# Two-block modulated sequence network with pooling, attention, recurrent mixing and MLPs

A Trainium2 kernel in Tile, and a series of changes to it. Each change is traced through the code, then its result is given.

The residual `x` stays in SBUF as one tile with two blocks of 128 tokens by 1024 features, while SP streams weights into small rotating pools. Activation and Vector split each operand of `mm3` into a `hi` and a `lo` part, and `mm3` accumulates three matmuls of these parts in PSUM. The first section runs under `tc.manual_schedule`, so the listed engines keep the written order; after `inorder.__exit__` the scheduler orders the work, and data dependencies follow the written order in both. A `FirstHalf` object makes 512 columns of a modulation vector: `sums` builds `ac` from `kt` 0 to 5 on Activation, Pool and Vector, and `rows` or `cols` adds `kt` 6 and 7 and sums over partitions on PE. A tile takes its slot at its first write, and tiles of one tag do so in the written order.

## The inputs

The reference program's inputs, by name, type and shape:

~~~text
x: float32 [1, 256, 1024]
c: float32 [1, 1024]
rel_bias: float32 [32, 16]
w_mod: float32 [2, 1024, 6144]
b_mod: float32 [2, 6144]
norm_mix: float32 [2, 1024]
norm_mlp: float32 [2, 1024]
w_pool: float32 [1, 4, 256, 256]
pool_scale: float32 [1, 1024]
w_qkv: float32 [1, 1024, 3072]
w_o: float32 [1, 1024, 1024]
w_up: float32 [2, 1024, 4096]
w_down: float32 [2, 4096, 1024]
norm_final: float32 [1024]
meta_tokens_2: float32 [16, 1024]
attn_norm_w_2: float32 [1, 1024]
w_in_2: float32 [1, 1024, 3600]
conv_w_2: float32 [1, 4, 1536]
a_log_2: float32 [1, 4]
dt_bias_2: float32 [1, 4]
gdn_norm_w_2: float32 [1, 128]
fgate_b_2: float32 [1, 8]
w_out_2: float32 [1, 1024, 1024]
ffn_norm_w_2: float32 [1, 1024]
w_gate_2: float32 [1, 1024, 2816]
w_up_2: float32 [1, 1024, 2816]
w_down_2: float32 [1, 2816, 1024]
final_norm_w_2: float32 [1024]
~~~

## The kernel

This version passes the check below. Parts that the changes do not touch are left out, as marked.

~~~python
import numpy as np
import concourse.bacc as bacc
import concourse.bass as bass
import concourse.tile as tile
from concourse import mybir
from concourse.bass_utils import run_bass_kernel_spmd
F32 = mybir.dt.float32
F32R = mybir.dt.float32r
I32 = mybir.dt.int32
AF = mybir.ActivationFunctionType
ALU = mybir.AluOpType
AX = mybir.AxisListType
P = 128
D = 1024
KT = D // P
S = 256
NMETA = 16
T2 = NMETA + S
DFF = 4096
DFF2 = 2816
EPS = 1e-6
NEG = -1e30
POOL_WINDOWS = (2, 4, 8, 16)
PADW = 16
NH = 16
GH = 4
FH = 8
PIECE = 1024
RSQRT_MAGIC = 1597463007.0
T5_STARTS = [0, 1, 2, 3, 4, 5, 6, 7, 8, 9, 10, 11, 12, 13, 14, 15, 16, 21, 27, 35, 46, 59, 77, 99, 128, 166, 216]
B_BAND = 0
B_EDGE = 4 * 128
B_PREV = B_EDGE + 4 * PADW
B_N = B_PREV + 4 * PADW
M_LVL = 0
M_FMASK = 7 * 128
M_TRIU = M_FMASK + T2
M_GT = M_TRIU + 128
M_N = M_GT + 128
# ... lines 40 to 67 left out
V_B = 7
def alternate(*gens):
    gens = list(gens)
    while gens:
        for g in list(gens):
            try:
                next(g)
            except StopIteration:
                gens.remove(g)
                continue
            yield
def interleave(main, filler, ratio=1.0):
    owed = 0.0
    for _ in main:
        owed += ratio
        while owed >= 1.0:
            owed -= 1.0
            next(filler, None)
    for _ in filler:
        pass
def build(tc, a, out, dbg=None):
# ... lines 89 to 92 left out
    with ctx:
        const = ctx.enter_context(tc.tile_pool(name="const", bufs=1))
        wraw = ctx.enter_context(tc.tile_pool(name="wraw", bufs=3))
        wsp = ctx.enter_context(tc.tile_pool(name="wsp", bufs=5))
        big = ctx.enter_context(tc.tile_pool(name="big", bufs=9))
        work = ctx.enter_context(tc.tile_pool(name="work", bufs=2))
        pacc = ctx.enter_context(tc.tile_pool(name="pacc", bufs=4, space=bass.MemoryType.PSUM))
        pmm = ctx.enter_context(tc.tile_pool(name="pmm", bufs=2, space=bass.MemoryType.PSUM))
        ptp = ctx.enter_context(tc.tile_pool(name="ptp", bufs=2, space=bass.MemoryType.PSUM))
        dram = ctx.enter_context(tc.tile_pool(name="dram", bufs=1, space=bass.MemoryType.DRAM))
        def acc_tile(name):
            return pacc.tile([P, 512], F32, tag="acc", name=name)
        def mm_tile(name):
            return pmm.tile([P, 512], F32, tag="mm", name=name)
        def tp_tile(name):
            return ptp.tile([P, 512], F32, tag="tp", name=name)
        def big_tile(name, dt=F32, cols=2176):
            return big.tile([P, cols], dt, tag="big", name=name)
        def raw_piece(src, name):
            cols = src.shape[1]
            r = wraw.tile([P, 2048], F32, tag="raw", name=name)
            sp.dma_start(r[:, :cols], src)
            return r
        class Chunk:
            def __init__(self, src, name, raw=None):
                self.src, self.name = src, name
                self.pieces = {}
                self.raw = {}
                if raw is not None:
                    sp.dma_start(raw[2], src)
                    self.raw[0] = raw[2]
            def piece(self, i):
                if i not in self.pieces:
                    c0 = i // 2 * 2048
                    if c0 not in self.raw:
                        n = min(2048, self.src.shape[1] - c0)
                        self.raw[c0] = raw_piece(self.src[:, c0:c0 + n], f"{self.name}_r{c0}")
                    r = self.raw[c0][:, i % 2 * PIECE:(i % 2 + 1) * PIECE]
                    hi = wsp.tile([P, PIECE], F32R, tag="whi", name=f"{self.name}_h{i}")
                    lo = wsp.tile([P, PIECE], F32R, tag="wlo", name=f"{self.name}_l{i}")
                    act.activation(hi, r, AF.Copy)
                    vec.tensor_tensor(lo, r, hi.bitcast(F32), ALU.subtract)
                    self.pieces[i] = (hi, lo)
                return self.pieces[i]
            def __call__(self, c, n):
                hi, lo = self.piece(c // PIECE)
                o = c % PIECE
                return hi[:, o:o + n], lo[:, o:o + n]
        def split_chunk(src, name):
            return Chunk(src, name)
        def mm3(ps, l, r, first, last):
            pe.matmul(ps, l[0], r[0], start=first, stop=False)
            pe.matmul(ps, l[0], r[1], start=False, stop=False)
            pe.matmul(ps, l[1], r[0], start=False, stop=last)
        x = const.tile([P, 2, D], F32, name="x")
        vecs = const.tile([P, 15 * KT], F32, name="vecs")
        nvec = a["vecs"].shape[1]
        sp.dma_start(vecs[:, :nvec], a["vecs"])
        ident = const.tile([P, P], F32, name="ident")
# ... lines 152 to 154 left out
        ones = const.tile([P, P], F32, name="ones")
        pool.memset(ones, 1.0)
        def vcol(v):
            return vecs[:, v * KT:(v + 1) * KT]
        def rsqrt_col(v, n, name, rows=P):
            y = work.tile([P, n], F32, tag=f"rs_y{n}", name=f"{name}_y", bufs=4)
            h = work.tile([P, n], F32, tag=f"rs_h{n}", name=f"{name}_h", bufs=2)
            t = work.tile([P, n], F32, tag=f"rs_t{n}", name=f"{name}_t", bufs=2)
            y, h, t = y[:rows], h[:rows], t[:rows]
            vec.tensor_scalar(y.bitcast(I32), v.bitcast(I32), -0.5, RSQRT_MAGIC, ALU.mult, ALU.add)
            vec.tensor_scalar(h, v, -0.5, None, ALU.mult)
            for _ in range(3):
                if n == 1:
                    vec.scalar_tensor_tensor(t, y, y, h, ALU.mult, ALU.mult)
                else:
                    vec.tensor_tensor(t, y, y, ALU.mult)
                    vec.tensor_tensor(t, t, h, ALU.mult)
                vec.scalar_tensor_tensor(y, t, 1.5, y, ALU.add, ALU.mult)
            return y
        def square_sum(src, ss, n, name, rows=P):
            sq = work.tile([P, 512], F32, tag="sq", name=f"{name}_sq{n}", bufs=1)
            act.activation(sq[:rows], src, AF.Square, accum_out=ss[:rows, n:n + 1])
        def ss_tile(name):
            return work.tile([P, 2], F32, tag="ss", name=f"{name}_ss", bufs=4)
        def row_rstd(ss, name, rows=P):
            v = work.tile([P, 1], F32, tag="ssv", name=f"{name}_v", bufs=4)
            vec.tensor_scalar(v[:rows], ss[:rows, 0:1], ss[:rows, 1:2], D * EPS, ALU.add, ALU.add)
            return rsqrt_col(v[:rows], 1, name, rows)
        def normed(xs, ss, name, rows=P):
            y = row_rstd(ss, name, rows)
            xn = big_tile(f"{name}_xn")[:rows, :D]
            for n in range(2):
                c = slice(n * 512, (n + 1) * 512)
                vec.tensor_scalar(xn[:, c], xs[:, c], y, 32.0, ALU.mult, ALU.mult)
            return xn
        def sums_of(xs, name, rows=P):
            ss = ss_tile(name)
            for n in range(2):
                square_sum(xs[:, n * 512:(n + 1) * 512], ss, n, name, rows)
            return ss
        def transposed_h(xn, scale, shift, hi, lo, c0, name, rows=P):
            for g in range(2):
                tp = tp_tile(f"{name}_tp{g}")
                for k in range(4):
                    kt = 4 * g + k
                    pe.transpose(tp[:, k * P:k * P + rows], xn[:, kt * P:(kt + 1) * P], ident[:rows, :rows])
                modulated_group(tp, scale, shift, hi, lo, c0, g, name, rows)
        def modulated_group(tp, scale, shift, hi, lo, c0, g, name, rows=P):
            if shift is not None:
                hf = t2k(f"{name}_hf{g}").rearrange("p (k n) -> p k n", k=4)
            for k in range(4):
                kt = 4 * g + k
                src = tp[:, k * P:k * P + rows]
                h_ap = hi[:, kt, c0:c0 + rows]
                if shift is None:
                    act.activation(h_ap, src, AF.Copy, scale=scale[:, kt:kt + 1])
                    vec.scalar_tensor_tensor(lo[:, kt, c0:c0 + rows], src, scale[:, kt:kt + 1],
                                             h_ap.bitcast(F32), ALU.mult, ALU.subtract)
                else:
                    act.activation(h_ap, src, AF.Identity, bias=shift[:, kt:kt + 1], scale=scale[:, kt:kt + 1])
                    vec.tensor_scalar(hf[:, k, :rows], src, scale[:, kt:kt + 1], shift[:, kt:kt + 1],
                                      ALU.mult, ALU.add)
            if shift is not None:
                for k2 in range(0, 4, 2):
                    ks = slice(4 * g + k2, 4 * g + k2 + 2)
                    vec.tensor_tensor(lo[:, ks, c0:c0 + rows], hf[:, k2:k2 + 2, :rows],
                                      hi[:, ks, c0:c0 + rows].bitcast(F32), ALU.subtract)
        def hl_tiles(name, n):
            hi = big_tile(f"{name}_hi", F32R)[:, :KT * n].rearrange("p (k n) -> p k n", k=KT)
            lo = big_tile(f"{name}_lo", F32R)[:, :KT * n].rearrange("p (k n) -> p k n", k=KT)
            return hi, lo
        p1ctx = ExitStack()
        ctx.callback(p1ctx.close)
        p1 = p1ctx.enter_context(tc.tile_pool(name="p1", bufs=1))
        def t2k(name, bufs=8):
            return p1.tile([P, 512], F32, tag="t2k", name=name, bufs=bufs)
        cact = const.tile([P, KT], F32, name="cact")
        act.activation(cact, vcol(V_C), AF.Silu)
        modcol = [const.tile([P, 4 * KT], F32, name=f"modcol{i}") for i in range(2)]
        gates = {}
        COL_OF = {0: 0, 1: 1, 3: 2, 4: 3}
        def gate_tile(i, j):
            if (i, j) not in gates:
                gates[i, j] = p1.tile([P, D], F32, tag="gate", name=f"gate{i}{j}", bufs=2)
            return gates[i, j]
        def col_bias(i, s, hf, tp):
            j = COL_OF[s] * KT + hf * 4
            b0 = (V_B + i * 4 + COL_OF[s]) * KT + hf * 4
            dst = modcol[i][:, j:j + 4]
            vec.tensor_tensor(dst, tp[:, :4], vecs[:, b0:b0 + 4], ALU.add)
            if s in (1, 4):
                nv = (V_NMIX0, V_NMLP0, V_NMIX1, V_NMLP1)[2 * i + (s == 4)] * KT + hf * 4
                vec.scalar_tensor_tensor(dst, dst, 1.0, vecs[:, nv:nv + 4], ALU.add, ALU.mult)
        def mod_units(i, s):
            units = []
            for hf in range(2):
                st = {}
                def unit(q, hf=hf, st=st):
                    r = p1.tile([P, 2048], F32, tag="mraw", name=f"wm{i}{s}{hf}{q}", bufs=2)
                    sp.dma_start(r, a["w_mod"][i, s, hf, q])
                    if q == 0:
                        st["ac"] = t2k(f"macc{i}{s}{hf}")
                    ac = st["ac"]
                    for k in range(4):
                        kt = 4 * q + k
                        w = r[:, k * 512:(k + 1) * 512]
                        if kt == 0:
                            vec.tensor_scalar(ac, w, cact[:, kt:kt + 1], None, ALU.mult)
                        else:
                            vec.scalar_tensor_tensor(ac, w, cact[:, kt:kt + 1], ac, ALU.mult, ALU.add)
                    if q == 0:
                        return
                    tp = tp_tile(f"mps{i}{s}{hf}")
                    if s in COL_OF:
                        for k in range(4):
                            pe.matmul(tp[:, k:k + 1], ac[:, k * P:(k + 1) * P], ones[:, 0:1], start=True, stop=True)
                        col_bias(i, s, hf, tp)
                    else:
                        pe.matmul(tp, ones, ac, start=True, stop=True)
                        j = 0 if s == 2 else 1
                        brow = t2k(f"brow{i}{s}{hf}")
                        sp.dma_start(brow, a["b_gate"][i, j, hf * 512:(hf + 1) * 512].partition_broadcast(P))
                        vec.tensor_tensor(gate_tile(i, j)[:, hf * 512:(hf + 1) * 512], tp, brow, ALU.add)
                units += [lambda u=unit: u(0), lambda u=unit: u(1)]
            return units
        def add_to_x(ps, tok, n, gate, ss, name):
            xs = x[:, tok, n * 512:(n + 1) * 512]
            if callable(gate):
                gate = gate()
            if gate is None:
                vec.tensor_tensor(xs, ps, xs, ALU.add)
            else:
                tmp = t2k(f"{name}_t")
                vec.tensor_tensor(tmp, ps, gate[:, n * 512:(n + 1) * 512], ALU.mult)
                vec.tensor_tensor(xs, tmp, xs, ALU.add)
            if ss is not None:
                square_sum(xs, ss, n, name)
        inorder = tc.manual_schedule(engines={mybir.EngineType.SP, mybir.EngineType.DVE, mybir.EngineType.PE, mybir.EngineType.Activation,
                                              mybir.EngineType.Pool})
        inorder.__enter__()
        rows0 = big_tile("rows0")
        pool.memset(rows0[:2, :D], 1.0)
        sp.dma_start(rows0[:1, :2 * D], a["rows0"][:, :2 * D])
        rows1 = big_tile("rows1")
        sp.dma_start(rows1[:1, :2 * D], a["rows0"][:, 2 * D:4 * D])
        rows2 = big_tile("rows2")
        sp.dma_start(rows2[:1, :D], a["rows0"][:, 4 * D:])
        bands = big_tile("bands")[:, :B_N]
        sp.dma_start(bands, a["bands"])
        cbc = t2k("cbc")[:, :2 * P].rearrange("p (k n) -> p k n", k=2)
        halves = [slice(hf * 512, (hf + 1) * 512) for hf in range(2)]
        def first_tiles(where, name):
            if where == "split":
                return [wsp.tile([P, PIECE], F32, tag=f"w{g}", name=f"{name}{g}") for g in ("hi", "lo")]
            pl, n = {"raw": (wraw, 3), "mraw": (p1, 2)}[where]
            r = pl.tile([P, 2048], F32, tag=where, name=name, bufs=n)
            return [r[:, :PIECE], r[:, PIECE:], r]
        class FirstHalf:
            def __init__(self, s, hf, where):
                self.s, self.hf = s, hf
                self.ac = t2k(f"macc0{s}{hf}")
                self.ws = []
                for q in range(2):
                    rr = first_tiles(where[q], f"wm0{s}{hf}{q}")
                    src = a["w_mod"][0, s, hf, q]
                    if where[q] == "split":
                        for g in range(2):
                            sp.dma_start(rr[g], src[:, g * PIECE:(g + 1) * PIECE])
                    else:
                        sp.dma_start(rr[2], src)
                    self.ws += [rr[k // 2][:, k % 2 * 512:(k % 2 + 1) * 512] for k in range(4)]
            def sums(self):
                ac, ws = self.ac, self.ws
                act.activation(ac, ws[0], AF.Copy, scale=cact[:, 0:1])
                for kt in range(1, 3):
                    pr = t2k(f"mpr0{self.s}{self.hf}{kt}")
                    act.activation(pr, ws[kt], AF.Copy, scale=cact[:, kt:kt + 1])
                    pool.tensor_tensor(ac, ac, pr, ALU.add)
                for kt in range(3, KT - 2):
                    vec.scalar_tensor_tensor(ac, ws[kt], cact[:, kt:kt + 1], ac, ALU.mult, ALU.add)
            def rows(self, tp):
                n, src = {0: (1, rows1[:, :D]), 1: (2, rows0[:, :D]), 2: (1, rows1[:, D:2 * D])}[self.s]
                pe.matmul(tp, ones[:n], src[:n, halves[self.hf]], start=True, stop=False)
                for kt in range(KT - 2, KT):
                    pe.matmul(tp, cbc[:, kt - KT + 2], self.ws[kt], start=False, stop=False)
                pe.matmul(tp, ones, self.ac, start=False, stop=True)
            def cols(self, tp):
                for k in range(4):
                    c = slice(k * P, (k + 1) * P)
                    for kt in range(KT - 2, KT):
                        pe.matmul(tp[:, k:k + 1], self.ws[kt][:, c], cact[:, kt:kt + 1], start=kt == KT - 2, stop=False)
                    pe.matmul(tp[:, k:k + 1], self.ac[:, c], ones[:, 0:1], start=False, stop=True)
        def pair_rstd(ss, name):
            v = work.tile([P, 2], F32, tag="ssv2", name=f"{name}_v", bufs=2)
            for t in range(2):
                vec.tensor_scalar(v[:, t:t + 1], ss[t][:, 0:1], ss[t][:, 1:2], D * EPS, ALU.add, ALU.add)
            y = rsqrt_col(v, 2, name)
            vec.tensor_scalar(y, y, 32.0, None, ALU.mult)
            return y
        nwp = []
        for hf in range(2):
            nwp.append(mm_tile(f"nw{hf}"))
            pe.matmul(nwp[hf], ones[:1], rows0[:1, D + hf * 512:D + (hf + 1) * 512], start=True, stop=True)
        ss = [sums_of(x[:, t], f"n0{t}") for t in range(2)]
        for k in range(2):
            act.activation(cbc[:, k], ones, AF.Copy, scale=cact[:, KT - 2 + k:KT - 1 + k])
        y = pair_rstd(ss, "n0")
        h0 = [big_tile(f"h0{t}")[:, :D] for t in range(2)]
        for hf, c in enumerate(halves):
            for t in range(2):
                vec.scalar_tensor_tensor(h0[t][:, c], x[:, t, c], y[:, t:t + 1], nwp[hf], ALU.mult, ALU.mult)
        late = []
        for s, hf, where in ((1, 0, ("raw", "raw")), (1, 1, ("raw", "split")),
                             (0, 0, ("split", "split")), (0, 1, ("split", "split"))):
            half = FirstHalf(s, hf, where)
            half.sums()
            tp = acc_tile(f"mps0{s}{hf}")
            half.rows(tp)
            late.append((s, halves[hf], tp))
            if len(late) > 1:
                s, c, tp = late.pop(0)
                for t in range(2):
                    vec.tensor_tensor(h0[t][:, c], h0[t][:, c], tp, ALU.mult if s else ALU.add)
        wp = Chunk(a["w_pool"], "wpool", first_tiles("mraw", "wpool"))
        g1 = [FirstHalf(2, 0, ("mraw", "raw")), FirstHalf(2, 1, ("raw", "raw"))]
        g1[0].sums()
        s, c, tp = late.pop(0)
        for t in range(2):
            vec.tensor_tensor(h0[t][:, c], h0[t][:, c], tp, ALU.add)
        for hf, c in enumerate(halves):
            psr = mm_tile(f"psr{hf}")
            pe.matmul(psr, ones[:1], rows2[:1, c], start=True, stop=True)
            act.activation(gate_tile(0, 0)[:, c], psr, AF.Copy)
        phi, plo = hl_tiles("pool", S)
        for g in range(4):
            pk = (mm_tile, tp_tile)[g % 2](f"pk{g}")
            band = bands[:, B_BAND + g * P:B_BAND + (g + 1) * P]
            edge = bands[:, B_EDGE + g * PADW:B_EDGE + (g + 1) * PADW]
            prev = bands[96:, B_PREV + g * PADW:B_PREV + (g + 1) * PADW]
            for k in range(2):
                f0 = (2 * g + k) * P
                o = pk[:, k * S:(k + 1) * S]
                l0, l1 = (h0[t][:, f0:f0 + P] for t in range(2))
                pe.matmul(o[:, :PADW], l0, edge, start=True, stop=True)
                pe.matmul(o[:, PADW:P], l0, band[:, PADW:], start=True, stop=True)
                pe.matmul(o[:, P:], l1, band, start=True, stop=False)
                pe.matmul(o[:, P:P + PADW], l0[96:], prev, start=False, stop=True)
            ks = slice(2 * g, 2 * g + 2)
            pv = pk.rearrange("p (k n) -> p k n", k=2)
            act.activation(phi[:, ks], pv, AF.Copy)
            vec.tensor_tensor(plo[:, ks], pv, phi[:, ks].bitcast(F32), ALU.subtract)
            if g % 2:
                wp.piece(g // 2)
        g1p = [tp_tile(f"mps02{hf}") for hf in range(2)]
        g1[0].rows(g1p[0])
        g1[1].sums()
        half = FirstHalf(4, 0, ("split", "split"))
        half2 = FirstHalf(3, 0, ("split", "split"))
        ss = [ss_tile(f"pool{t}") for t in range(2)]
        accs = {}
        for n in range(2):
            for t in range(2):
                ts = slice(t * P, (t + 1) * P)
                ps = accs[t, n] = acc_tile(f"pool{t}{n}")
                for gg in range(2):
                    g = 2 * n + gg
                    for k in range(2):
                        c = (g * 2 + k) * 256
                        kt = 2 * g + k
                        o = ps[:, gg * 256:(gg + 1) * 256]
                        mm3(o, (phi[:, kt, ts], plo[:, kt, ts]), wp(c, 256), k == 0, k == 1)
            if n == 0:
                g1[1].rows(g1p[1])
        for hf, c in enumerate(halves):
            vec.tensor_tensor(gate_tile(0, 0)[:, c], gate_tile(0, 0)[:, c], g1p[hf], ALU.mult)
            for t in range(2):
                add_to_x(accs[t, hf], t, hf, gates[0, 0], ss[t], f"pool{t}{hf}")
            if hf == 0:
                half.sums()
        half2.sums()
        y = pair_rstd(ss, "mlp0n")
        mps = acc_tile("mps040")
        half.cols(mps)
        col_bias(0, 4, 0, mps)
        mps = acc_tile("mps030")
        half2.cols(mps)
        xn0 = []
        for t in range(2):
            xn = big_tile(f"mlp0_xn{t}")[:, :D]
            for hf, c in enumerate(halves):
                act.activation(xn[:, c], x[:, t, c], AF.Copy, scale=y[:, t:t + 1])
            xn0.append([(mm_tile, tp_tile)[t](f"mlp0{t}_tp{g}") for g in range(2)])
            for kt in range(KT):
                pe.transpose(xn0[t][kt // 4][:, kt % 4 * P:(kt % 4 + 1) * P], xn[:, kt * P:(kt + 1) * P], ident)
        half = FirstHalf(4, 1, ("split", "mraw"))
        half3 = FirstHalf(3, 1, ("mraw", "raw"))
        wu0 = Chunk(a["w_up_0"][0], "wu00")
        half.sums()
        col_bias(0, 3, 0, mps)
        mlp0_h = hl_tiles("mlp0", S)
        mod0 = (modcol[0][:, 3 * KT:4 * KT], modcol[0][:, 2 * KT:3 * KT])
        modulated_group(xn0[0][0], *mod0, *mlp0_h, 0, 0, "mlp00")
        mps = acc_tile("mps041")
        half.cols(mps)
        col_bias(0, 4, 1, mps)
        half3.sums()
        mps = acc_tile("mps031")
        half3.cols(mps)
        modulated_group(xn0[1][0], *mod0, *mlp0_h, P, 0, "mlp01")
        for i in range(2):
            wu0.piece(i)
        col_bias(0, 3, 1, mps)
        for t in range(2):
            modulated_group(xn0[t][1], *mod0, *mlp0_h, t * P, 1, f"mlp0{t}")
        inorder.__exit__(None, None, None)
        pending = mod_units(0, 5) + [u for s in (1, 0, 2, 4, 3, 5) for u in mod_units(1, s)]
        def ride(left):
            if len(pending) > left:
                pending.pop(0)()
        def modulated(i, which, ss, hi, lo, name):
            A = modcol[i][:, (2 * which + 1) * KT:(2 * which + 2) * KT]
            sh = modcol[i][:, (2 * which) * KT:(2 * which + 1) * KT]
            for t in range(2):
                transposed_h(normed(x[:, t], ss[t], f"{name}n{t}"), A, sh, hi, lo, t * P, f"{name}{t}")
        def hl(pair, kt, cols):
            return pair[0][:, kt, cols], pair[1][:, kt, cols]
        def ws_steps(w, h, ft, ps, c0=0, n=S):
            for kt in range(KT):
                mm3(ps, w(ft * PIECE + kt * P, P), hl(h, kt, slice(c0, c0 + n)), kt == 0, kt == KT - 1)
                if kt % 4 == 3:
                    yield
        def weights_stationary(w, h, ft, ps, c0=0, n=S):
            for _ in ws_steps(w, h, ft, ps, c0, n):
                pass
        def tm_steps(w, h, tok0, m, ps):
            for kt in range(KT):
                mm3(ps, hl(h, kt, slice(tok0, tok0 + m)), w(kt * 512, 512), kt == 0, kt == KT - 1)
                if kt % 2:
                    yield
        def token_major(w, h, tok0, m, ps):
            for _ in tm_steps(w, h, tok0, m, ps):
                pass
        def split_to(dst_hi, dst_lo, src):
            act.activation(dst_hi, src, AF.Copy)
            vec.tensor_tensor(dst_lo, src, dst_hi.bitcast(F32), ALU.subtract)
        def rows_steps(nchunk, chunk, aT, gate, name, ss):
            ac = {(t, n): acc_tile(f"{name}{t}{n}") for t in range(2) for n in range(2)}
            def one(j, w, k, t, n, kk):
                c = k * D + n * 512
                mm3(ac[t, n], aT(j, k, t), w(c, 512), j == 0 and k == 0, j == nchunk - 1 and k == kk - 1)
            for j in range(nchunk):
                w, kk = chunk(j)
                if j < nchunk - 1:
                    for k in range(kk):
                        for t in range(2):
                            for n in range(2):
                                one(j, w, k, t, n, kk)
                            yield j
                else:
                    for k in range(kk):
                        w.piece(k)
                    for t in range(2):
                        for n in range(2):
                            for k in range(kk):
                                one(j, w, k, t, n, kk)
                            add_to_x(ac[t, n], t, n, gate, ss[t], f"{name}{t}{n}")
                        yield j
        def rows_into_x(nchunk, chunk, aT, gate, name):
            ss = [ss_tile(f"{name}{t}") for t in range(2)]
            for _ in rows_steps(nchunk, chunk, aT, gate, name, ss):
                pass
            return ss
        def mlp(i, ss, h=None):
# ... lines 528 to 530 left out
            def act2(src, name):
                r = t2k(f"{name}r")
                act.activation(r, src, AF.Relu)
                sq = t2k(f"{name}q")
                act.activation(sq, r, AF.Square)
                return sq
            def a_tile(j):
                return big_tile(f"a{i}{j}", F32R)[:, :2048].rearrange("p (h k n) -> p h k n", h=2, k=4)
            def up_first():
                w = split_chunk(a["w_up0"], f"wu{i}0")
                ab = a_tile(0)
                for t in range(2):
                    ps = mm_tile(f"up{i}0{t}")
                    token_major(w, h, t * P, P, ps)
                    sq = act2(ps, f"up{i}0{t}")
                    tp = tp_tile(f"upt{i}{t}")
                    for k in range(4):
                        pe.transpose(tp[:, k * P:(k + 1) * P], sq[:, k * P:(k + 1) * P], ident)
# ... lines 549 to 552 left out
            def up(j):
                w = wu0 if (i, j) == (0, 0) else split_chunk(a[f"w_up_{i}"][j - i], f"wu{i}{j}")
                ab = a_tile(j)
                for pr in range(2):
                    ps = mm_tile(f"up{i}{j}{pr}")
                    for q in range(2):
                        weights_stationary(w, h, 2 * pr + q, ps[:, q * S:(q + 1) * S])
# ... lines 560 to 567 left out
                return ab
            acts = {0: up_first() if i else up(0)}
            def chunk(j):
                if j < 7:
                    acts[j + 1] = up(j + 1)
                return split_chunk(a["w_down"][i, j], f"wd{i}{j}"), 4
# ... lines 574 to 576 left out
        def softmax_rows(ps, bias, n, name):
            p = work.tile([P, T2], F32, tag="prob", name=f"{name}_p", bufs=4)[:, :n]
            m = work.tile([P, 1], F32, tag="pmax", name=f"{name}_m", bufs=4)
            nm = work.tile([P, 1], F32, tag="pnmax", name=f"{name}_nm", bufs=4)
            sm = work.tile([P, 1], F32, tag="psum", name=f"{name}_s", bufs=4)
            rs = work.tile([P, 1], F32, tag="prs", name=f"{name}_rs", bufs=4)
            vec.tensor_tensor_reduce(out=p, in0=ps, in1=bias, scale=1.0, scalar=-3e38, op0=ALU.add, op1=ALU.max,
                                     accum_out=m)
            vec.tensor_scalar(nm, m, -1.0, None, ALU.mult)
# ... lines 586 to 589 left out
        toep = dram.tile([NH, 384], F32, name="toep")
        def rel_bias_vector():
            rb = t2k("rb")[:32, :NH]
            oh = t2k("oh")[:32, :384]
            sp.dma_start(rb, a["rel_bias"])
            sp.dma_start(oh, a["onehot"])
            ps = tp_tile("rbps")
            pe.matmul(ps[:NH, :384], rb, oh, start=True, stop=True)
            wv = t2k("wv")[:NH, :384]
            vec.tensor_copy(wv[:, :256], ps[:NH, :256])
            vec.memset(wv[:, 256:], NEG)
            sp.dma_start(toep, wv)
        def attention(i, ss):
# ... lines 603 to 609 left out
            def values(n):
                w = split_chunk(a["w_v"][n], f"wv{n}")
                for t in range(2):
                    ps = mm_tile(f"v{n}{t}")
                    yield from tm_steps(w, h, t * P, P, ps)
                    act.activation(vt[:, t, n * 512:(n + 1) * 512], ps, AF.Copy)
                    ride(4)
            def project(half):
                for which, dst, sc in ((0, qT, 0.125), (1, kT, 1.0)):
                    w = split_chunk(a["w_qk"][2 * which + half], f"wqk{which}{half}")
                    for pr in range(2):
                        ps = mm_tile(f"qk{which}{half}{pr}")
                        for q in range(2):
                            yield from ws_steps(w, h, 2 * pr + q, ps[:, q * S:(q + 1) * S])
                        ride(4)
                        kt = 4 * half + 2 * pr
                        o4 = dst[:, kt:kt + 2].rearrange("p k (t n) -> p (k t) n", t=2)
                        p4 = ps.rearrange("p (a n) -> p a n", n=P)
                        act.activation(o4, p4[:, :, ::-1] if which == 0 else p4, AF.Copy, scale=sc)
            def heads(h0, h1, s_tile, t_tile):
                st = {}
                def scores(hd):
                    kt, rows = hd // 2, slice(64 * (hd % 2), 64 * (hd % 2) + 64)
                    T = p1.tile([P, 256], F32, tag="toep", name=f"toep{hd}", bufs=4)
# ... lines 634 to 645 left out
                def transposes(hd):
                    pp = st[hd]
                    tp = t_tile(f"pt{hd}")
                    for t in range(2):
                        for b in range(t + 1):
                            c = (t + b) * P
                            pe.transpose(tp[:, c:c + P], pp[t][:, b * P:(b + 1) * P], ident)
                    pt = t2k(f"pT{hd}")[:, :384]
                    act.activation(pt, tp[:, :384], AF.Copy)
                    st[hd] = pt
                def pv(hd):
                    kt, rows = hd // 2, slice(64 * (hd % 2), 64 * (hd % 2) + 64)
                    if hd % 2 == 0:
                        st["po"] = t_tile(f"pv{kt}")
                    po, pt = st["po"], st.pop(hd)
                    vh = [vt[:, b, hd * 64:(hd + 1) * 64] for b in range(2)]
                    pe.matmul(po[rows, 0:P], vh[0], pt[:, 0:P], start=True, stop=True)
                    pe.matmul(po[rows, P:2 * P], vh[0], pt[:, P:2 * P], start=True, stop=False)
                    pe.matmul(po[rows, P:2 * P], vh[1], pt[:, 2 * P:3 * P], start=False, stop=True)
                    if hd % 2:
                        pr = po[:, :S].rearrange("p (t n) -> p t n", t=2)[:, :, ::-1]
                        oh2, ol2 = (o[:, kt].rearrange("p (t n) -> p t n", t=2) for o in ohl)
                        split_to(oh2, ol2, pr)
                for step in range(h0, h1 + 2):
                    if step < h1:
                        scores(step)
# ... lines 672 to 682 left out
            def filler():
                yield from values(1)
                yield from project(1)
# ... lines 686 to 690 left out
            def first_wo():
                for _ in range(8):
                    next(wo)
                    yield
# ... lines 695 to 698 left out
        def stop_here(tag):
            if dbg != tag:
                return False
            for t in range(2):
                sp.dma_start(out[t * P:(t + 1) * P], x[:, t])
            return True
# ... lines 705 to 716 left out
        def wide_row(src, name):
            row = big_tile(name)[:, :D]
            sp.dma_start(row, src.partition_broadcast(P))
            return row
# ... lines 721 to 735 left out
        p2 = ctx.enter_context(tc.tile_pool(name="p2", bufs=1, reuse_waits="tile"))
        masks = p2.tile([P, M_N], F32, name="masks")
# ... lines 738 to 740 left out
        def t4(tag, name, bufs=1):
            return p2.tile([P, GH, P], F32, tag=tag, name=name, bufs=bufs)
        def row272(name):
            return p2.tile([P, T2], F32, tag="conv_y", name=name, bufs=2)
        CH = [(0, NMETA), (NMETA, P), (NMETA + P, P)]
# ... lines 746 to 759 left out
        gnw = p2.tile([P, P], F32, name="gnw")
# ... lines 761 to 768 left out
        wsr = p2.tile([P, KT * 16], F32, name="wsr")
        wsh = p2.tile([P, KT * 16], F32R, name="wsh")
        wsl = p2.tile([P, KT * 16], F32R, name="wsl")
# ... lines 772 to 774 left out
        grow = p2.tile([P, 16], F32, name="grow")
# ... lines 776 to 782 left out
        sm = p2.tile([P, 3, 16], F32, name="sm")
# ... lines 784 to 788 left out
        def b3(ap2):
            return ap2.unsqueeze(1).broadcast_to([P, 3, ap2.shape[1]])
        zz = p2.tile([P, 3, 12], F32, name="zz")
        nz = p2.tile([P, 3, 12], F32, name="nz")
        lg = p2.tile([P, 3, 12], F32, name="lg")
        beta = p2.tile([P, 3, 4], F32, name="beta")
        ea = p2.tile([P, 4], F32, name="ea")
        gg = p2.tile([P, 3, 4], F32, name="gg")
        logf = p2.tile([P, 3, 8], F32, name="logf")
# ... lines 798 to 817 left out
        fcd = dram.tile([2, FH, T2], F32, name="fcd")
# ... lines 819 to 822 left out
        convw = p2.tile([P, 12, 4], F32, name="convw")
        sp.dma_start(convw, a["conv_w"])
        def conv_proj(chunk, dst, ci):
            w = split_chunk(a["w_in"][ci], f"wi{chunk}")
            for h in range(4):
# ... lines 828 to 830 left out
                cb = p2.tile([P, T2 + 4], F32, tag="conv_b", name=f"cb{chunk}{h}", bufs=2)
# ... lines 832 to 839 left out
        def bh(ap2, c, n=P):
            return ap2.unsqueeze(2).broadcast_to([c, GH, n])
        def small(name, n=GH, bufs=2):
            return p2.tile([P, n], F32, tag=f"sm_{name}", name=name, bufs=bufs)
        G = [{} for _ in CH]
        state = [None]
        done = set()
        def v3(t, c):
            return t[:c, :, :c]
        def ps3(t, c, n):
            return t[:c, :GH * n].rearrange("p (h n) -> p h n", h=GH)
        def tmp(name):
            return t4("tmp", name, 6)
        def gdn_prep(i):
# ... lines 854 to 880 left out
            for h in range(GH):
                sq = work.tile([P, 512], F32, tag="sq", name=f"{nm}sq{h}", bufs=1)
# ... lines 883 to 902 left out
        def gdn_inverse(i):
# ... lines 904 to 907 left out
            def masked(n):
                am = tmp(f"{nm}am{n}")
                mk = masks[:c, M_LVL + n * P:M_LVL + n * P + c].unsqueeze(1).broadcast_to([c, GH, c])
                vec.tensor_tensor(v3(am, c), v3(at, c), mk, ALU.mult)
                return am
            N = st["N"] = t4("N", f"{nm}N", 3)
# ... lines 914 to 916 left out
            while (1 << n) < c:
# ... lines 918 to 921 left out
                T = tmp(f"{nm}Ts{n}")
# ... lines 923 to 927 left out
                X = tmp(f"{nm}Xs{n}")
# ... lines 929 to 955 left out
        def gdn_state(i):
# ... lines 957 to 1007 left out
            for h in range(GH):
                sq = work.tile([P, 512], F32, tag="sq", name=f"{nm}so{h}", bufs=1)
# ... lines 1010 to 1026 left out
        def fox_values():
            w = split_chunk(a["w_zv"][1], "wfv")
            for c0, m, dst in ((0, NMETA, fvm), (NMETA, P, fv[:, 0]), (NMETA + P, P, fv[:, 1])):
                ps = mm_tile(f"fv{c0}")
                yield from tm_steps(w, u, c0, m, ps[:m])
                act.activation(dst, ps[:m], AF.Copy)
        def fox_qk():
            pool.memset(qa[64:66], 1.0)
            pool.memset(ka[64:66], 1.0)
            sp.dma_start(qa[65:66], fcd[0:1][:, :, NMETA:])
            sp.dma_start(ka[64:65], fcd[1:2])
            for ci, dst, c0, n, sc in ((3, qa, NMETA, S, 0.125), (4, ka, 0, T2, 1.0)):
                w = split_chunk(a["w_in"][ci], f"wi{ci}")
                for ft in range(4):
                    ps = mm_tile(f"fqk{ci}{ft}")[:, :n]
                    yield from ws_steps(w, u, ft, ps, c0, n)
                    for e in range(2):
                        act.activation(dst[:64, 2 * ft + e], ps[64 * e:64 * e + 64], AF.Copy, scale=sc)
        def fox_heads():
            st = {}
            def scores(h):
                ps = mm_tile(f"fs{h}")
                offs = (0, NMETA + P)
                for t in range(2):
                    n = NMETA + P * (t + 1)
                    pe.matmul(ps[:, offs[t]:offs[t] + n], qa[:66, h, t * P:(t + 1) * P], ka[:66, h, :n],
                              start=True, stop=True)
                st[h] = []
                for t in range(2):
                    n = NMETA + P * (t + 1)
                    st[h].append(softmax_rows(ps[:, offs[t]:offs[t] + n], masks[:, M_FMASK + T2 - n:M_FMASK + T2], n,
                                              f"fm{h}{t}"))
# ... lines 1059 to 1104 left out
            def both(i):
                yield from gdn_prep(i)
                yield from gdn_inverse(i)
# ... lines 1108 to 1115 left out
        def fox():
            yield from conv_proj(2, gv, 2)
            yield from conv_proj(0, gq, 0)
            done.add("conv")
            yield from fox_values()
            yield from fox_qk()
            yield from fox_heads()
        interleave(gdn(), fox(), 0.75)
        def mixed(j, k, t):
            src = (ogdn, ofox)[j]
            return src[:, 0, k, t * P:(t + 1) * P], src[:, 1, k, t * P:(t + 1) * P]
# ... lines 1127 to 1132 left out
        NJ = DFF2 // 256
        def fa_tile(j):
            return big_tile(f"fa{j}", F32R)[:, :1024].rearrange("p (s k n) -> p s k n", s=2, k=2)
        def swi(ps, name):
            sg = t4("tmp", name, 6).rearrange("p h n -> p (h n)")
            act.activation(sg[:, :S], ps[:, :S], AF.Silu)
            vec.tensor_tensor(sg[:, S:], sg[:, :S], ps[:, S:], ALU.mult)
            return sg[:, S:]
# ... lines 1141 to 1153 left out
        def gate_up(j):
            w = split_chunk(a["w_gu"][j - 1], f"wgu{j}")
            ab = fa_tile(j)
            for ft in range(2):
                ps = mm_tile(f"gu{j}{ft}")
                for q in range(2):
                    weights_stationary(w, fh, 2 * ft + q, ps[:, q * S:(q + 1) * S])
                split_to(ab[:, 0, ft], ab[:, 1, ft], swi(ps, f"sg{j}{ft}"))
            return ab
        fw = wide_row(a["final_norm_w"], "fw")
        facts = {0: gate_up_first()}
        def fchunk(j):
            if j < NJ - 1:
                facts[j + 1] = gate_up(j + 1)
            return split_chunk(a["w_fd"][j], f"wfd{j}"), 2
# ... lines 1169 to 1177 left out
def layout(inp):
    f = np.ascontiguousarray
    g = lambda n: np.asarray(inp[n])
    def col(v):
        return v.reshape(KT, P).T
    def kmajor(w, cols):
        k, n = w.shape
        return f(w.reshape(k // P, P, n // cols, cols).transpose(2, 1, 0, 3).reshape(n // cols, P, (k // P) * cols))
    def ftmajor(w, cols=512):
        k, n = w.shape
        v = w.reshape(k // P, P, n // cols, cols // P, P).transpose(2, 1, 3, 0, 4)
        return f(v.reshape(n // cols, P, (cols // P) * k))
    def rowchunk(w, rows):
        k, n = w.shape
        return f(w.reshape(k // rows, rows // P, P, n).transpose(0, 2, 1, 3).reshape(k // rows, P, (rows // P) * n))
# ... lines 1193 to 1236 left out
def program(arrays, dbg=None):
    nc = bacc.Bacc("TRN2", target_bir_lowering=False, num_devices=1)
    aps = {}
    feeds = {}
    for name, arr in arrays.items():
        feeds[f"in_{name}_dram"] = arr
        aps[name] = nc.dram_tensor(f"in_{name}_dram", arr.shape, mybir.dt.from_np(arr.dtype),
                                   kind="ExternalInput").ap()
    out = nc.dram_tensor("out_0_dram", (S, D), F32, kind="ExternalOutput").ap()
    with tile.TileContext(nc, schedule_with_timeline_sim=True) as tc:
        build(tc, aps, out, dbg)
    return nc, feeds
def kernel(**inputs):
    arrays = layout(inputs)
    nc, feeds = program(arrays)
    r = run_bass_kernel_spmd(nc, [feeds], core_ids=[0])
    return r.results[0]["out_0_dram"].reshape(1, S, D)
~~~

## The check

Each version is built for the chip and then run in the instruction-level simulator with its race detector on. The run must end, and the outputs must be finite and agree with the reference within bounds. A version can fail by a data race (a PSUM bank conflict among them), a semaphore race, a deadlock, NaN or inf, wrong values, a read of memory that it has not written, or a refusal by the build. The simulator fills memory that was never written with NaN and refuses most reads of bytes that still belong to an earlier tile. Tile gives a tile its slot at its first write; tiles of one tag take their slots in the order in which the code first writes them, while other ready work may be reordered; a deadlock over slots is found when the kernel is built.

## Change 1, to the kernel above

~~~diff
--- before.py
+++ after.py
@@ -289,7 +289,7 @@
                 vec.tensor_tensor(xs, tmp, xs, ALU.add)
             if ss is not None:
                 square_sum(xs, ss, n, name)
-        inorder = tc.manual_schedule(engines={mybir.EngineType.SP, mybir.EngineType.DVE, mybir.EngineType.PE, mybir.EngineType.Activation,
+        inorder = tc.manual_schedule(engines={mybir.EngineType.SP, mybir.EngineType.DVE, mybir.EngineType.Activation,
                                               mybir.EngineType.Pool})
         inorder.__enter__()
         rows0 = big_tile("rows0")
@@ -323,15 +323,16 @@
                     else:
                         sp.dma_start(rr[2], src)
                     self.ws += [rr[k // 2][:, k % 2 * 512:(k % 2 + 1) * 512] for k in range(4)]
-            def sums(self):
+            def products(self):
                 ac, ws = self.ac, self.ws
                 act.activation(ac, ws[0], AF.Copy, scale=cact[:, 0:1])
                 for kt in range(1, 3):
                     pr = t2k(f"mpr0{self.s}{self.hf}{kt}")
                     act.activation(pr, ws[kt], AF.Copy, scale=cact[:, kt:kt + 1])
                     pool.tensor_tensor(ac, ac, pr, ALU.add)
+            def sums(self):
                 for kt in range(3, KT - 2):
-                    vec.scalar_tensor_tensor(ac, ws[kt], cact[:, kt:kt + 1], ac, ALU.mult, ALU.add)
+                    vec.scalar_tensor_tensor(self.ac, self.ws[kt], cact[:, kt:kt + 1], self.ac, ALU.mult, ALU.add)
             def rows(self, tp):
                 n, src = {0: (1, rows1[:, :D]), 1: (2, rows0[:, :D]), 2: (1, rows1[:, D:2 * D])}[self.s]
                 pe.matmul(tp, ones[:n], src[:n, halves[self.hf]], start=True, stop=False)
@@ -358,15 +359,24 @@
         ss = [sums_of(x[:, t], f"n0{t}") for t in range(2)]
         for k in range(2):
             act.activation(cbc[:, k], ones, AF.Copy, scale=cact[:, KT - 2 + k:KT - 1 + k])
+        for hf, c in enumerate(halves):
+            psr = tp_tile(f"psr{hf}")
+            pe.matmul(psr, ones[:1], rows2[:1, c], start=True, stop=True)
+            act.activation(gate_tile(0, 0)[:, c], psr, AF.Copy)
         y = pair_rstd(ss, "n0")
         h0 = [big_tile(f"h0{t}")[:, :D] for t in range(2)]
         for hf, c in enumerate(halves):
             for t in range(2):
                 vec.scalar_tensor_tensor(h0[t][:, c], x[:, t, c], y[:, t:t + 1], nwp[hf], ALU.mult, ALU.mult)
         late = []
+        def apply():
+            s, c, tp = late.pop(0)
+            for t in range(2):
+                vec.tensor_tensor(h0[t][:, c], h0[t][:, c], tp, ALU.mult if s else ALU.add)
         for s, hf, where in ((1, 0, ("raw", "raw")), (1, 1, ("raw", "split")),
                              (0, 0, ("split", "split")), (0, 1, ("split", "split"))):
             half = FirstHalf(s, hf, where)
+            half.products()
             half.sums()
             tp = acc_tile(f"mps0{s}{hf}")
             half.rows(tp)
@@ -408,8 +418,8 @@
         g1p = [tp_tile(f"mps02{hf}") for hf in range(2)]
         g1[0].rows(g1p[0])
         g1[1].sums()
-        half = FirstHalf(4, 0, ("split", "split"))
-        half2 = FirstHalf(3, 0, ("split", "split"))
+        sc2 = FirstHalf(4, 0, ("split", "split"))
+        sh2 = FirstHalf(3, 0, ("split", "split"))
         ss = [ss_tile(f"pool{t}") for t in range(2)]
         accs = {}
         for n in range(2):
@@ -423,21 +433,18 @@
                         kt = 2 * g + k
                         o = ps[:, gg * 256:(gg + 1) * 256]
                         mm3(o, (phi[:, kt, ts], plo[:, kt, ts]), wp(c, 256), k == 0, k == 1)
-            if n == 0:
-                g1[1].rows(g1p[1])
+        g1[1].rows(g1p[1])
         for hf, c in enumerate(halves):
             vec.tensor_tensor(gate_tile(0, 0)[:, c], gate_tile(0, 0)[:, c], g1p[hf], ALU.mult)
+            if hf:
+                sc2.products()
             for t in range(2):
                 add_to_x(accs[t, hf], t, hf, gates[0, 0], ss[t], f"pool{t}{hf}")
-            if hf == 0:
-                half.sums()
-        half2.sums()
+        sc2.sums()
+        sh2.products()
         y = pair_rstd(ss, "mlp0n")
         mps = acc_tile("mps040")
-        half.cols(mps)
-        col_bias(0, 4, 0, mps)
-        mps = acc_tile("mps030")
-        half2.cols(mps)
+        sc2.cols(mps)
         xn0 = []
         for t in range(2):
             xn = big_tile(f"mlp0_xn{t}")[:, :D]
@@ -446,21 +453,27 @@
             xn0.append([(mm_tile, tp_tile)[t](f"mlp0{t}_tp{g}") for g in range(2)])
             for kt in range(KT):
                 pe.transpose(xn0[t][kt // 4][:, kt % 4 * P:(kt % 4 + 1) * P], xn[:, kt * P:(kt + 1) * P], ident)
-        half = FirstHalf(4, 1, ("split", "mraw"))
-        half3 = FirstHalf(3, 1, ("mraw", "raw"))
+        sh2.sums()
+        mps2 = acc_tile("mps030")
+        sh2.cols(mps2)
+        col_bias(0, 4, 0, mps)
+        sc2b = FirstHalf(4, 1, ("split", "mraw"))
+        sh2b = FirstHalf(3, 1, ("mraw", "raw"))
         wu0 = Chunk(a["w_up_0"][0], "wu00")
-        half.sums()
-        col_bias(0, 3, 0, mps)
+        sc2b.products()
+        col_bias(0, 3, 0, mps2)
         mlp0_h = hl_tiles("mlp0", S)
         mod0 = (modcol[0][:, 3 * KT:4 * KT], modcol[0][:, 2 * KT:3 * KT])
         modulated_group(xn0[0][0], *mod0, *mlp0_h, 0, 0, "mlp00")
+        sc2b.sums()
+        sh2b.products()
         mps = acc_tile("mps041")
-        half.cols(mps)
+        sc2b.cols(mps)
+        modulated_group(xn0[1][0], *mod0, *mlp0_h, P, 0, "mlp01")
         col_bias(0, 4, 1, mps)
-        half3.sums()
+        sh2b.sums()
         mps = acc_tile("mps031")
-        half3.cols(mps)
-        modulated_group(xn0[1][0], *mod0, *mlp0_h, P, 0, "mlp01")
+        sh2b.cols(mps)
         for i in range(2):
             wu0.piece(i)
         col_bias(0, 3, 1, mps)
~~~

The change takes PE off the manual schedule, splits `sums` into `products` and `sums`, adds an early `psr` loop, and reorders the modulation work around the pooling and first MLP. Two things are to be checked: whether every `FirstHalf`, both `g1` entries included, has `products` write its `ac` before `sums` reads it, and whether `mps` and `mps2` each reach the matching `col_bias`.

Ten `FirstHalf` objects are made. The loop's four run `half.products()` and then `half.sums()`, and `sc2`, `sh2`, `sc2b` and `sh2b` each have both calls in that order. The lines `g1[0].sums()` and `g1[1].sums()` stand unchanged, and no `products` call names either object. After the split `sums` holds only `kt` 3 to 5.

So in `g1[0].sums()` the Vector instruction for `kt` 3 reads `macc020` as its addend, and the same instruction is that tile's first write. By then `cbc` and three tiles for each of the four loop objects, thirteen in all, have gone through the eight `t2k` slots. The bytes under `macc020` belong to an earlier tile, and the read is refused. `g1[1]` has the same fault, but Vector is pinned and reaches `g1[0]` first.

`mps` carries `sc2.cols` to `col_bias(0, 4, 0, mps)`, `mps2` carries `sh2.cols` to `col_bias(0, 3, 0, mps2)`, and the second halves pair likewise. That place holds; on a chip the stale addend would still spoil the gate.

Verdict: it reads memory that it has not written, or goes out of bounds.

Result: the version read memory that it had not written, or went out of bounds.

~~~text
RuntimeError: Attempt to read data for sbuf tensor macc020_254 (id: 57) accessed memory that's potentially conflicting with
  - macc010_156 (line 230, 
~~~

## Change 2, to the kernel above

~~~diff
--- before.py
+++ after.py
@@ -289,7 +289,7 @@
                 vec.tensor_tensor(xs, tmp, xs, ALU.add)
             if ss is not None:
                 square_sum(xs, ss, n, name)
-        inorder = tc.manual_schedule(engines={mybir.EngineType.SP, mybir.EngineType.DVE, mybir.EngineType.PE, mybir.EngineType.Activation,
+        inorder = tc.manual_schedule(engines={mybir.EngineType.SP, mybir.EngineType.DVE, mybir.EngineType.Activation,
                                               mybir.EngineType.Pool})
         inorder.__enter__()
         rows0 = big_tile("rows0")
@@ -323,15 +323,16 @@
                     else:
                         sp.dma_start(rr[2], src)
                     self.ws += [rr[k // 2][:, k % 2 * 512:(k % 2 + 1) * 512] for k in range(4)]
-            def sums(self):
+            def products(self):
                 ac, ws = self.ac, self.ws
                 act.activation(ac, ws[0], AF.Copy, scale=cact[:, 0:1])
                 for kt in range(1, 3):
                     pr = t2k(f"mpr0{self.s}{self.hf}{kt}")
                     act.activation(pr, ws[kt], AF.Copy, scale=cact[:, kt:kt + 1])
                     pool.tensor_tensor(ac, ac, pr, ALU.add)
+            def sums(self):
                 for kt in range(3, KT - 2):
-                    vec.scalar_tensor_tensor(ac, ws[kt], cact[:, kt:kt + 1], ac, ALU.mult, ALU.add)
+                    vec.scalar_tensor_tensor(self.ac, self.ws[kt], cact[:, kt:kt + 1], self.ac, ALU.mult, ALU.add)
             def rows(self, tp):
                 n, src = {0: (1, rows1[:, :D]), 1: (2, rows0[:, :D]), 2: (1, rows1[:, D:2 * D])}[self.s]
                 pe.matmul(tp, ones[:n], src[:n, halves[self.hf]], start=True, stop=False)
@@ -358,33 +359,36 @@
         ss = [sums_of(x[:, t], f"n0{t}") for t in range(2)]
         for k in range(2):
             act.activation(cbc[:, k], ones, AF.Copy, scale=cact[:, KT - 2 + k:KT - 1 + k])
+        for hf, c in enumerate(halves):
+            psr = tp_tile(f"psr{hf}")
+            pe.matmul(psr, ones[:1], rows2[:1, c], start=True, stop=True)
+            act.activation(gate_tile(0, 0)[:, c], psr, AF.Copy)
         y = pair_rstd(ss, "n0")
         h0 = [big_tile(f"h0{t}")[:, :D] for t in range(2)]
         for hf, c in enumerate(halves):
             for t in range(2):
                 vec.scalar_tensor_tensor(h0[t][:, c], x[:, t, c], y[:, t:t + 1], nwp[hf], ALU.mult, ALU.mult)
         late = []
+        def apply():
+            s, c, tp = late.pop(0)
+            for t in range(2):
+                vec.tensor_tensor(h0[t][:, c], h0[t][:, c], tp, ALU.mult if s else ALU.add)
         for s, hf, where in ((1, 0, ("raw", "raw")), (1, 1, ("raw", "split")),
                              (0, 0, ("split", "split")), (0, 1, ("split", "split"))):
             half = FirstHalf(s, hf, where)
+            half.products()
             half.sums()
             tp = acc_tile(f"mps0{s}{hf}")
             half.rows(tp)
             late.append((s, halves[hf], tp))
             if len(late) > 1:
-                s, c, tp = late.pop(0)
-                for t in range(2):
-                    vec.tensor_tensor(h0[t][:, c], h0[t][:, c], tp, ALU.mult if s else ALU.add)
+                apply()
         wp = Chunk(a["w_pool"], "wpool", first_tiles("mraw", "wpool"))
         g1 = [FirstHalf(2, 0, ("mraw", "raw")), FirstHalf(2, 1, ("raw", "raw"))]
-        g1[0].sums()
-        s, c, tp = late.pop(0)
-        for t in range(2):
-            vec.tensor_tensor(h0[t][:, c], h0[t][:, c], tp, ALU.add)
-        for hf, c in enumerate(halves):
-            psr = mm_tile(f"psr{hf}")
-            pe.matmul(psr, ones[:1], rows2[:1, c], start=True, stop=True)
-            act.activation(gate_tile(0, 0)[:, c], psr, AF.Copy)
+        apply()
+        wp.piece(0)
+        g1[0].products()
+        wp.piece(1)
         phi, plo = hl_tiles("pool", S)
         for g in range(4):
             pk = (mm_tile, tp_tile)[g % 2](f"pk{g}")
@@ -403,13 +407,15 @@
             pv = pk.rearrange("p (k n) -> p k n", k=2)
             act.activation(phi[:, ks], pv, AF.Copy)
             vec.tensor_tensor(plo[:, ks], pv, phi[:, ks].bitcast(F32), ALU.subtract)
-            if g % 2:
-                wp.piece(g // 2)
+            if g == 1:
+                g1[0].sums()
+            if g == 2:
+                g1[1].products()
         g1p = [tp_tile(f"mps02{hf}") for hf in range(2)]
         g1[0].rows(g1p[0])
         g1[1].sums()
-        half = FirstHalf(4, 0, ("split", "split"))
-        half2 = FirstHalf(3, 0, ("split", "split"))
+        sc2 = FirstHalf(4, 0, ("split", "split"))
+        sh2 = FirstHalf(3, 0, ("split", "split"))
         ss = [ss_tile(f"pool{t}") for t in range(2)]
         accs = {}
         for n in range(2):
@@ -423,21 +429,18 @@
                         kt = 2 * g + k
                         o = ps[:, gg * 256:(gg + 1) * 256]
                         mm3(o, (phi[:, kt, ts], plo[:, kt, ts]), wp(c, 256), k == 0, k == 1)
-            if n == 0:
-                g1[1].rows(g1p[1])
+        g1[1].rows(g1p[1])
         for hf, c in enumerate(halves):
             vec.tensor_tensor(gate_tile(0, 0)[:, c], gate_tile(0, 0)[:, c], g1p[hf], ALU.mult)
+            if hf:
+                sc2.products()
             for t in range(2):
                 add_to_x(accs[t, hf], t, hf, gates[0, 0], ss[t], f"pool{t}{hf}")
-            if hf == 0:
-                half.sums()
-        half2.sums()
+        sc2.sums()
+        sh2.products()
         y = pair_rstd(ss, "mlp0n")
         mps = acc_tile("mps040")
-        half.cols(mps)
-        col_bias(0, 4, 0, mps)
-        mps = acc_tile("mps030")
-        half2.cols(mps)
+        sc2.cols(mps)
         xn0 = []
         for t in range(2):
             xn = big_tile(f"mlp0_xn{t}")[:, :D]
~~~

The change takes PE off the manual schedule, splits `sums` into `products` and `sums`, moves the `psr` loop and `wp.piece` calls earlier, and reorders work up to the `xn0` transposes. Two things are to be checked: whether `half` and `half3` have `ac` written before their `sums` calls, and whether each `modcol[0]` column read by `modulated_group` comes from the `cols` result of its own section.

`half = FirstHalf(4, 1, ("split", "mraw"))` is followed by `half.sums()`, and `half3` by `half3.sums()`. Neither gets a `products` call, and `sums` now covers only `kt` 3 to 5. The first Vector instruction of `half.sums()` therefore reads `macc041` as addend while being its first write. Twenty-nine `t2k` tiles precede it: `cbc`, twelve in the loop, six for `g1`, six for `sc2` and `sh2`, and four from `add_to_x`. Eight slots have been reused, so the read falls on an earlier tile's bytes and is refused there.

At the second place `mps` is still `mps040`, filled by `sc2.cols(mps)`. `col_bias(0, 3, 0, mps)` thus puts a scale result into shift columns 16 to 19. `col_bias(0, 4, 0, mps)` is gone, so columns 24 to 27 are never written, yet `modulated_group` reads them for g = 0. That is a second fault. It is met later: its Activation reads also take `shift`, which `col_bias` writes on Vector, and pinned Vector reaches that only after `half.sums()`.

Verdict: it reads memory that it has not written, or goes out of bounds.

Result: the version read memory that it had not written, or went out of bounds.

~~~text
RuntimeError: Attempt to read data for sbuf tensor macc041_518 (id: 103) accessed memory that's potentially conflicting with
  - mpr0401_435 (line 230, 
~~~

## Change 3, to the kernel above

~~~diff
--- before.py
+++ after.py
@@ -323,15 +323,16 @@
                     else:
                         sp.dma_start(rr[2], src)
                     self.ws += [rr[k // 2][:, k % 2 * 512:(k % 2 + 1) * 512] for k in range(4)]
-            def sums(self):
+            def products(self):
                 ac, ws = self.ac, self.ws
                 act.activation(ac, ws[0], AF.Copy, scale=cact[:, 0:1])
                 for kt in range(1, 3):
                     pr = t2k(f"mpr0{self.s}{self.hf}{kt}")
                     act.activation(pr, ws[kt], AF.Copy, scale=cact[:, kt:kt + 1])
                     pool.tensor_tensor(ac, ac, pr, ALU.add)
+            def sums(self):
                 for kt in range(3, KT - 2):
-                    vec.scalar_tensor_tensor(ac, ws[kt], cact[:, kt:kt + 1], ac, ALU.mult, ALU.add)
+                    vec.scalar_tensor_tensor(self.ac, self.ws[kt], cact[:, kt:kt + 1], self.ac, ALU.mult, ALU.add)
             def rows(self, tp):
                 n, src = {0: (1, rows1[:, :D]), 1: (2, rows0[:, :D]), 2: (1, rows1[:, D:2 * D])}[self.s]
                 pe.matmul(tp, ones[:n], src[:n, halves[self.hf]], start=True, stop=False)
@@ -358,33 +359,36 @@
         ss = [sums_of(x[:, t], f"n0{t}") for t in range(2)]
         for k in range(2):
             act.activation(cbc[:, k], ones, AF.Copy, scale=cact[:, KT - 2 + k:KT - 1 + k])
+        for hf, c in enumerate(halves):
+            psr = tp_tile(f"psr{hf}")
+            pe.matmul(psr, ones[:1], rows2[:1, c], start=True, stop=True)
+            act.activation(gate_tile(0, 0)[:, c], psr, AF.Copy)
         y = pair_rstd(ss, "n0")
         h0 = [big_tile(f"h0{t}")[:, :D] for t in range(2)]
         for hf, c in enumerate(halves):
             for t in range(2):
                 vec.scalar_tensor_tensor(h0[t][:, c], x[:, t, c], y[:, t:t + 1], nwp[hf], ALU.mult, ALU.mult)
         late = []
+        def apply():
+            s, c, tp = late.pop(0)
+            for t in range(2):
+                vec.tensor_tensor(h0[t][:, c], h0[t][:, c], tp, ALU.mult if s else ALU.add)
         for s, hf, where in ((1, 0, ("raw", "raw")), (1, 1, ("raw", "split")),
                              (0, 0, ("split", "split")), (0, 1, ("split", "split"))):
             half = FirstHalf(s, hf, where)
+            half.products()
             half.sums()
             tp = acc_tile(f"mps0{s}{hf}")
             half.rows(tp)
             late.append((s, halves[hf], tp))
             if len(late) > 1:
-                s, c, tp = late.pop(0)
-                for t in range(2):
-                    vec.tensor_tensor(h0[t][:, c], h0[t][:, c], tp, ALU.mult if s else ALU.add)
+                apply()
         wp = Chunk(a["w_pool"], "wpool", first_tiles("mraw", "wpool"))
         g1 = [FirstHalf(2, 0, ("mraw", "raw")), FirstHalf(2, 1, ("raw", "raw"))]
-        g1[0].sums()
-        s, c, tp = late.pop(0)
-        for t in range(2):
-            vec.tensor_tensor(h0[t][:, c], h0[t][:, c], tp, ALU.add)
-        for hf, c in enumerate(halves):
-            psr = mm_tile(f"psr{hf}")
-            pe.matmul(psr, ones[:1], rows2[:1, c], start=True, stop=True)
-            act.activation(gate_tile(0, 0)[:, c], psr, AF.Copy)
+        apply()
+        wp.piece(0)
+        g1[0].products()
+        wp.piece(1)
         phi, plo = hl_tiles("pool", S)
         for g in range(4):
             pk = (mm_tile, tp_tile)[g % 2](f"pk{g}")
@@ -403,13 +407,15 @@
             pv = pk.rearrange("p (k n) -> p k n", k=2)
             act.activation(phi[:, ks], pv, AF.Copy)
             vec.tensor_tensor(plo[:, ks], pv, phi[:, ks].bitcast(F32), ALU.subtract)
-            if g % 2:
-                wp.piece(g // 2)
+            if g == 1:
+                g1[0].sums()
+            if g == 2:
+                g1[1].products()
         g1p = [tp_tile(f"mps02{hf}") for hf in range(2)]
         g1[0].rows(g1p[0])
         g1[1].sums()
-        half = FirstHalf(4, 0, ("split", "split"))
-        half2 = FirstHalf(3, 0, ("split", "split"))
+        sc2 = FirstHalf(4, 0, ("split", "split"))
+        sh2 = FirstHalf(3, 0, ("split", "split"))
         ss = [ss_tile(f"pool{t}") for t in range(2)]
         accs = {}
         for n in range(2):
@@ -423,21 +429,18 @@
                         kt = 2 * g + k
                         o = ps[:, gg * 256:(gg + 1) * 256]
                         mm3(o, (phi[:, kt, ts], plo[:, kt, ts]), wp(c, 256), k == 0, k == 1)
-            if n == 0:
-                g1[1].rows(g1p[1])
+        g1[1].rows(g1p[1])
         for hf, c in enumerate(halves):
             vec.tensor_tensor(gate_tile(0, 0)[:, c], gate_tile(0, 0)[:, c], g1p[hf], ALU.mult)
+            if hf:
+                sc2.products()
             for t in range(2):
                 add_to_x(accs[t, hf], t, hf, gates[0, 0], ss[t], f"pool{t}{hf}")
-            if hf == 0:
-                half.sums()
-        half2.sums()
+        sc2.sums()
+        sh2.products()
         y = pair_rstd(ss, "mlp0n")
         mps = acc_tile("mps040")
-        half.cols(mps)
-        col_bias(0, 4, 0, mps)
-        mps = acc_tile("mps030")
-        half2.cols(mps)
+        sc2.cols(mps)
         xn0 = []
         for t in range(2):
             xn = big_tile(f"mlp0_xn{t}")[:, :D]
@@ -446,21 +449,27 @@
             xn0.append([(mm_tile, tp_tile)[t](f"mlp0{t}_tp{g}") for g in range(2)])
             for kt in range(KT):
                 pe.transpose(xn0[t][kt // 4][:, kt % 4 * P:(kt % 4 + 1) * P], xn[:, kt * P:(kt + 1) * P], ident)
-        half = FirstHalf(4, 1, ("split", "mraw"))
-        half3 = FirstHalf(3, 1, ("mraw", "raw"))
+        sh2.sums()
+        mps2 = acc_tile("mps030")
+        sh2.cols(mps2)
+        col_bias(0, 4, 0, mps)
+        sc2b = FirstHalf(4, 1, ("split", "mraw"))
+        sh2b = FirstHalf(3, 1, ("mraw", "raw"))
         wu0 = Chunk(a["w_up_0"][0], "wu00")
-        half.sums()
-        col_bias(0, 3, 0, mps)
+        sc2b.products()
+        col_bias(0, 3, 0, mps2)
         mlp0_h = hl_tiles("mlp0", S)
         mod0 = (modcol[0][:, 3 * KT:4 * KT], modcol[0][:, 2 * KT:3 * KT])
         modulated_group(xn0[0][0], *mod0, *mlp0_h, 0, 0, "mlp00")
+        sc2b.sums()
+        sh2b.products()
         mps = acc_tile("mps041")
-        half.cols(mps)
+        sc2b.cols(mps)
+        modulated_group(xn0[1][0], *mod0, *mlp0_h, P, 0, "mlp01")
         col_bias(0, 4, 1, mps)
-        half3.sums()
+        sh2b.sums()
         mps = acc_tile("mps031")
-        half3.cols(mps)
-        modulated_group(xn0[1][0], *mod0, *mlp0_h, P, 0, "mlp01")
+        sh2b.cols(mps)
         for i in range(2):
             wu0.piece(i)
         col_bias(0, 3, 1, mps)
~~~

The change splits `sums` into `products` and `sums`, moves the `psr` loop and `wp.piece` calls earlier, and reorders modulation work up to the first MLP, all engines staying in order. Two things are to be checked: whether each `FirstHalf` runs `products`, `sums` and then its `rows` or `cols`, and whether the new first-write order of the `whi`, `wlo`, `t2k` and `acc` tiles lets every slot come free.

Ten `FirstHalf` objects are made. The loop calls `half.products()`, `half.sums()`, `half.rows(tp)` for four. `g1[0]` has `products` between the `wp.piece` calls, `sums` at `g == 1` and `rows` after the `pk` loop; `g1[1]` has `products` at `g == 2`, then `sums`, then `rows`. `sc2`, `sh2`, `sc2b` and `sh2b` each run `products`, `sums`, `cols`. Every `ac` holds `kt` 0 to 5 when PE reads it.

At most five `t2k` tiles are in use together, `cbc`, both `g1` accumulators and two `pr`, against eight slots. `acc` serves four tiles emptied by four `apply()` calls, then four `accs` emptied by four `add_to_x` calls, then four `mps` tiles. The loop fills five `whi` and five `wlo` slots and has read them all. Two `wp` pieces, two for `sc2` and two for `sh2` make six, so the last `sh2` pair waits for piece 0. The `mm3` calls at `n` 0 release it, and they need only DMAs that SP issued earlier. The `sc2b` pair follows `sh2.cols`. Every slot comes free.

Verdict: it passes the check.

Result: the version passed the check.

## Change 4, on top of change 3

~~~diff
--- before.py
+++ after.py
@@ -289,7 +289,7 @@
                 vec.tensor_tensor(xs, tmp, xs, ALU.add)
             if ss is not None:
                 square_sum(xs, ss, n, name)
-        inorder = tc.manual_schedule(engines={mybir.EngineType.SP, mybir.EngineType.DVE, mybir.EngineType.PE, mybir.EngineType.Activation,
+        inorder = tc.manual_schedule(engines={mybir.EngineType.SP, mybir.EngineType.DVE, mybir.EngineType.Activation,
                                               mybir.EngineType.Pool})
         inorder.__enter__()
         rows0 = big_tile("rows0")
@@ -441,6 +441,8 @@
         y = pair_rstd(ss, "mlp0n")
         mps = acc_tile("mps040")
         sc2.cols(mps)
+        mps2 = acc_tile("mps030")
+        sh2.cols(mps2)
         xn0 = []
         for t in range(2):
             xn = big_tile(f"mlp0_xn{t}")[:, :D]
@@ -450,8 +452,6 @@
             for kt in range(KT):
                 pe.transpose(xn0[t][kt // 4][:, kt % 4 * P:(kt % 4 + 1) * P], xn[:, kt * P:(kt + 1) * P], ident)
         sh2.sums()
-        mps2 = acc_tile("mps030")
-        sh2.cols(mps2)
         col_bias(0, 4, 0, mps)
         sc2b = FirstHalf(4, 1, ("split", "mraw"))
         sh2b = FirstHalf(3, 1, ("mraw", "raw"))
~~~

The change takes PE off the manual schedule and moves the `mps030` tile and `sh2.cols(mps2)` ahead of the `xn0` loop, leaving `sh2.sums()` after it. Two things are to be checked: whether the `ac` that `sh2.cols` reads holds the terms of `kt` 0 to 5, and whether accumulation groups sharing a PSUM bank stay unbroken when the scheduler orders PE.

`sh2.products()` writes `ac` from `ws[0]`, `ws[1]` and `ws[2]`. `sh2.cols(mps2)` now stands next among the accesses of that tile, and `sh2.sums()`, which adds `kt` 3, 4 and 5, stands after the `xn0` loop. Dependencies follow the written order: the matmul on `self.ac` waits for the Pool additions, and the Vector writes of `sums` wait for that matmul's read. A freed PE cannot reverse this. `cols` adds `kt` 6 and 7 itself, so `mps2` holds five of eight terms, and 384 of the 1024 products are missing. The later `sums` result is read by nothing.

Each accumulator is `[P, 512]` in F32, exactly one 2 KiB bank, and accesses to one bank of a tile stay in written order. The four column groups of `cols` therefore run one after another, and that place holds.

`col_bias(0, 3, 0, mps2)` puts the short sums into columns 16 to 19 of `modcol[0]`. `modulated_group` adds them as the shift of the first 512 features for all 256 tokens. Every read is of written memory, so the kernel ends with wrong values.

Verdict: it gives wrong values.

Result: the version gave wrong values.

~~~text
output 0 (1, 256, 1024): relative error 1.395e-01 (under 2e-2 is asked for); farthest at (0, 229, 395): 7.9130988121032715 for 39.91535186767578
~~~

## Change 5, on top of change 3

~~~diff
--- before.py
+++ after.py
@@ -289,7 +289,7 @@
                 vec.tensor_tensor(xs, tmp, xs, ALU.add)
             if ss is not None:
                 square_sum(xs, ss, n, name)
-        inorder = tc.manual_schedule(engines={mybir.EngineType.SP, mybir.EngineType.DVE, mybir.EngineType.PE, mybir.EngineType.Activation,
+        inorder = tc.manual_schedule(engines={mybir.EngineType.SP, mybir.EngineType.DVE, mybir.EngineType.Activation,
                                               mybir.EngineType.Pool})
         inorder.__enter__()
         rows0 = big_tile("rows0")
~~~

The change removes PE from the engines of `tc.manual_schedule`, so the scheduler may order the matmuls and transposes of that section. Two things are to be checked: whether accumulation groups sharing a bank, as in `cols`, `pk` and `accs`, each finish before another `start=True` there, and whether the `acc`, `mm` and `tp` slots come free under the fixed order of the other four engines.

Every `acc`, `mm` and `tp` tile is `[P, 512]` in F32, one 2 KiB bank. The Trainium skill, page PSUM, states that a starting matmul clears the written bits of the whole bank in the quadrants it writes, so a start inside an open group would lose a partial sum. `cols` runs four groups of three matmuls in one tile, `pk` opens `o[:, P:]` and closes it with `prev`, and each of `accs` has two groups of six. Accesses to one bank of a tile stay in written order, so each group closes first. Only matmuls of different tiles in different banks can change places.

`acc` serves four loop tiles, four `accs` and four `mps` tiles; four `apply()` and four `add_to_x` calls stand between. `tp` serves `psr`, `pk`, `g1p` and `xn0[1]` in pairs, `mm` serves `nwp`, `pk` and `xn0[0]`. Each pair's readers are written before the next pair's first matmul, and first writes in a tag keep that order. The pinned readers thus wait only on earlier matmuls, and every slot comes free.

Verdict: it passes the check.

Result: the version passed the check.
